# A change to a kernel

A Trainium2 kernel in raw Bass. Each change is traced through the code before it is run; then its result is given, and at the end why.

## The inputs

From the reference program:

~~~python
D_MODEL = 1024
BATCH = 1
SEQ = 1024
DEPTH = 2
GRID_W = 64
CTX_LEN = 256
CONV_WIDTH = 3
D_CONV = 512
N_DIFF_HEADS = 4
DIFF_QK_DIM = 64
DIFF_V_DIM = 128
D_ATTN = N_DIFF_HEADS * DIFF_V_DIM
N_FOURIER_GROUPS = 8
FOURIER_GROUP = D_MODEL // N_FOURIER_GROUPS
D_FF = 4 * D_MODEL
Q_BLOCK = 128
ROPE_BASE = 10000.0
LN_EPS = 1e-6
SUBLN_EPS = 1e-5
DEEPNORM_ALPHA = (2.0 * DEPTH) ** 0.25
DEEPNORM_BETA = (8.0 * DEPTH) ** -0.25
N_EVEN = (DEPTH + 1) // 2
N_ODD = DEPTH // 2
COL_CONV = 3 * D_CONV
COL_Q = N_DIFF_HEADS * 2 * DIFF_QK_DIM
COL_K = N_DIFF_HEADS * 2 * DIFF_QK_DIM
COL_V = D_ATTN
Q0 = COL_CONV
K0 = Q0 + COL_Q
V0 = K0 + COL_K
D_IN = V0 + COL_V
DEPTH_2 = 1
N_META = 16
D_MIX = D_MODEL
D_POOL = D_MIX // 4
POOL_WINDOWS = (2, 4, 8, 16)
POOL_GROUPS = len(POOL_WINDOWS)
POOL_GW = D_POOL // POOL_GROUPS
D_CONV_2 = D_MIX // 4
CONV_K = 31
D_RNN = D_MIX - D_POOL - D_CONV_2
RG_HEADS = 8
RG_HD = D_RNN // RG_HEADS
RG_CONV_K = 4
RG_C = 8.0
D_FF_2 = 4 * D_MODEL
def setup_inputs(seed=0):
    out = dict(first_inputs(seed))
    for name, value in second_inputs(seed + 1).items():
        if name != "x":
            out[name + "_2"] = value
    return out
def setup_inputs(seed=0):
    import zlib
    import numpy as np
    out = dict(_drawn_inputs(seed))
    spreads = {}
    factors = {'ctx': 4.651,
     'ada_b': 4.2,
     'lambda_qk': 8.0,
     'subln_g': 8.0,
     'convb_dw_b_2': 6.079,
     'convb_ln_g_2': 3.813,
     'convb_ln_b_2': 8.0,
     'rg_b_a_2': 31.682,
     'rg_b_x_2': 8.0,
     'pool_scale_2': 3.05}
    for name, (base, spread) in spreads.items():
        noise = np.random.default_rng([zlib.crc32(name.encode()), seed]).standard_normal(out[name].shape)
        drawn = base * np.exp(spread * noise) if base else spread * noise
        out[name] = __import__('jax').numpy.asarray(drawn.astype(out[name].dtype))
    for name, factor in factors.items():
        out[name] = (out[name] * factor).astype(out[name].dtype)
    return out
~~~

## The kernel

This version passes the check below. Parts that the changes do not touch are left out, as marked.

~~~python
import math
from contextlib import ExitStack
import numpy as np
import concourse.bass as bass
from concourse import mybir
P = 128
F32 = mybir.dt.float32
F32R = mybir.dt.float32r
ALU = mybir.AluOpType
ACT = mybir.ActivationFunctionType
AX_X = mybir.AxisListType.X
T = 1024
D = 1024
TT = T // P
KT = D // P
CH = 512
NCH = T // CH
TPC = CH // P
# ... lines 19 to 28 left out
DEPTH = 2
ALPHA = (2.0 * DEPTH) ** 0.25
# ... lines 31 to 47 left out
    start, at, groups = {}, 0, []
# ... lines 49 to 58 left out
class Signal:
# ... lines 60 to 62 left out
    def inc(self, *key):
        self.count += self.step
        if key and key in self.value and self.value[key] != self.count:
            raise ValueError(f"{self.sem} {key} is signalled twice or in another order")
        self.value[key] = self.count
        return self.sem, self.step
    def also(self, *key):
        self.value[key] = self.count
    def at(self, *key):
        if key not in self.value and not self.of.counting:
            raise KeyError(f"{self.sem} {key}")
        return self.sem, self.value.get(key, 0)
# ... lines 75 to 78 left out
        self.engine, self.seen = engine, {}
    def wait_ge(self, sem, value):
        if value > self.seen.get(id(sem), 0):
            self.seen[id(sem)] = value
            self.engine.wait_ge(sem, value)
# ... lines 84 to 106 left out
    def __init__(self, pieces, after=None, gate=None, zero=False, size=UNIT, ada=None, att=None):
        self.pieces, self.after, self.gate, self.zero = pieces, after, gate, zero
        self.size, self.ada, self.att = size, ada, att
        self.spot, self.before, self.left_by = None, [], ()
class Kernel:
# ... lines 112 to 129 left out
    def place(self, name, at, shape, dtype=F32):
        return self.nc.alloc_sbuf_tensor_at(name, shape, dtype, offset=self.base + at)
    def allocate(self):
        self.base = (self.nc.sbuf_base + 31) // 32 * 32
        self.col_at, self.col_groups, n_cols = vector_columns()
        at = 0
# ... lines 136 to 207 left out
        self.XF = place("XF", u_at + 32 * KB, [P, TT, D])
        fold = [P, KT, TPC, P]
# ... lines 210 to 252 left out
        self.dve_done, self.zeroed, self.dve_hat = s("dve_done"), s("zeroed"), s("dve_hat")
        self.dve_gained, self.folded = s("dve_gained"), s("folded")
        self.ident_ok, self.pool_gained = s("ident_ok"), s("pool_gained")
        self.pool_step, self.pool_done, self.att_lo = s("pool_step"), s("pool_done"), s("att_lo")
# ... lines 257 to 267 left out
        self.row_g_in, self.row_b_in, self.meta_in = d("row_g_in"), d("row_b_in"), d("meta_in")
        self.gelu_out, self.gelu_back = [d(f"gelu_out{i}") for i in range(3)], [d(f"gelu_back{i}") for i in range(4)]
    def columns(self, name, i=0, n=1):
        at = self.col_at[name] + i
# ... lines 272 to 276 left out
    def plan_units(self):
# ... lines 278 to 318 left out
        def queries(h):
            for half in range(2):
                units.append(Unit(twice(self.d_q, h, 0, half * CH, CH, 0) + twice(self.d_q, h, 1, half * CH, CH, CH),
                                  after=both("q", h), att=("q", h, half)))
        for h in range(HEADS):
# ... lines 324 to 328 left out
            units.append(Unit(twice(self.d_kc, h, 0, 0, CTX, 0) + twice(self.d_kc, h, 1, 0, CTX, CTX) +
                              [(lambda r, h=h: self.V[h % 2][:, T:KEYS].rearrange("p (k n) -> p k n", k=CTT),
                                v[:, TT:TT + CTT, :])],
                              after=[("kc", h), ("v", TT), ("v", TT + 1)], att=("x", h, 0)))
            units.append(Unit([(lambda r: r[:, 0:T].rearrange("p (k n) -> p k n", k=TT), v[:, 0:TT, :])],
                              after=[("v", t) for t in range(TT)], att=("v", h, 0)))
# ... lines 335 to 371 left out
        order, blk_first = {}, {}
# ... lines 373 to 386 left out
        self.first, at = {}, 0
# ... lines 388 to 455 left out
        name, blk, what, j = u.spot
# ... lines 457 to 473 left out
        u.before = [("product", (name, blk - 1), "6")] if blk and (what, j) == ("u", 1) else left[hi] + (left[lo] if early else [])
# ... lines 475 to 506 left out
    on = Waits(sp)
    a, at = k.a, 0
# ... lines 509 to 531 left out
def act_weights(k, act, on, s):
    u, n = k.split[s], k.split[s].size
    if u.gate:
        on.wait_ge(*k.gated_ok.at(s))
    else:
        on.wait_ge(*k.landed(u))
    k.wait_left(on, u.before)
    act_hi(k, act, on, u.hi[:, 0:n], u.raw[:, 0:n], "w", s)
def dve_weights(k, dve, on, s):
    u, n = k.split[s], k.split[s].size
    on.wait_ge(*k.landed(u))
    if u.gate:
        on.wait_ge(*k.gate_ok.at(*u.gate))
        dve.tensor_tensor(u.raw, u.raw, k.row_gate[:], ALU.mult).then_inc(*k.gated_ok.inc(s))
        k.gated_ok.also("gate", *u.gate)
    k.wait_left(on, u.before)
    dve_lo(k, dve, on, u.lo[:, 0:n], u.raw[:, 0:n], u.hi[:, 0:n], "w", s)
    for v in k.beside.get(s, ()):
        dve_ada(k, dve, on, v, (k.row_g, k.row_b)[v.ada[1] % 2][:])
def act_ada_load(k, act, on, u, stage):
    name, blk = stage
    e = u.n % (2 * FB)
    before = {4: 0, 5: 1, 6: 4, 7: 6}
# ... lines 555 to 561 left out
def dve_ada(k, dve, on, u, acc):
# ... lines 563 to 565 left out
    if i == 0:
# ... lines 567 to 571 left out
        elif layer == 1:
            on.wait_ge(*k.ada_summed.at(0, 5))
            on.wait_ge(*k.pool_gained.at("post0", TT - 3))
            on.wait_ge(*k.dve_gained.at("post0", TT - 1))
        dve.tensor_scalar(acc, u.raw, c, None, ALU.mult).then_inc(*k.ada_x_ok.inc(layer, part, i))
    else:
        on.wait_ge(*k.ada_x_ok.at(layer, part, i - 1))
        dve.scalar_tensor_tensor(acc, u.raw, c, acc, ALU.mult, ALU.add).then_inc(*k.ada_x_ok.inc(layer, part, i))
# ... lines 580 to 586 left out
def dve_mod(k, dve, on, layer, part, conds=1):
# ... lines 588 to 613 left out
def act_gate_row(k, act, on, layer, which):
    on.wait_ge(*k.gate_turned.at(layer, which, KT - 1))
    if which == 1:
        on.wait_ge(*k.gated_ok.at("gate", layer, 0))
    elif layer == 1:
        on.wait_ge(*k.gated_ok.at("gate", 0, 1))
    for i in range(2):
        m = act.copy(k.row_gate[:, i * CH:(i + 1) * CH], k.bank("gate", layer, which, i))
    m.then_inc(*k.gate_ok.inc(layer, which))
# ... lines 623 to 636 left out
def act_root(k, act, on, rows, *key):
    s = k.small[0:rows, k.smalls.of(*key), :]
    on.wait_ge(*k.measured.at(*key))
    act.activation(s[:, 14:15], s[:, 13:14], ACT.Sqrt, bias=k.eps[0:rows, 0:1]).then_inc(*k.rooted.inc(*key))
def dve_scale(k, dve, on, rows, rms, *key):
    s = k.small[0:rows, k.smalls.of(*key), :]
    on.wait_ge(*k.rooted.at(*key))
    m = dve.reciprocal(s[:, 15:16], s[:, 14:15])
    if not rms:
        m.then_inc(*k.step.inc())
        on.wait_ge(*k.step.now())
        m = dve.tensor_scalar(s[:, 14:15], s[:, 12:13], s[:, 15:16], -1.0, ALU.mult, ALU.mult)
    m.then_inc(*k.scaled.inc(*key))
# ... lines 650 to 694 left out
def act_start(k, act, on):
# ... lines 696 to 701 left out
    def hat(t):
        src, dst, _ = token_tile(k, t)
        act_root(k, act, on, P, "x", t)
        scale, bias = scale_bias(k, P, False, "x", t)
        on.wait_ge(*k.scaled.at("x", t))
        act.activation(dst, src, ACT.Identity, bias=bias, scale=scale).then_inc(*k.hat_ok.inc("x", t))
        load(t + 3)
# ... lines 709 to 720 left out
def dve_start(k, dve, on):
# ... lines 722 to 725 left out
    at = 0
# ... lines 727 to 736 left out
    dve.tensor_reduce(k.lam[:, 0:2], pairs, AX_X, ALU.add).then_inc(*k.lam_ok.inc("sums"))
# ... lines 738 to 740 left out
    dve.tensor_scalar(k.lam[:, 4:5], k.lam[:, 4:5], -LAM_INIT, None, ALU.add).then_inc(*k.lam_ok.inc())
    def hat(t):
        src, _, landed = token_tile(k, t)
        on.wait_ge(*landed.at("in"))
        dve_measure(k, dve, on, src, P, D, False, "x", t)
        dve_scale(k, dve, on, P, False, "x", t)
    def mod(part):
        on.wait_ge(*k.ada_taken.at(0, part, KT - 1))
        for half in range(2):
# ... lines 750 to 760 left out
def pe_turn_chunk(k, pe, on, stage, c, src, ready, groups=range(KT)):
# ... lines 762 to 777 left out
def dve_turn_chunk(k, dve, on, stage, c, between=None):
# ... lines 779 to 867 left out
    scale, shift = (lambda i: k.mod[:, 0, 8 + i:9 + i]), (lambda i: k.mod[:, 0, i:i + 1])
# ... lines 869 to 924 left out
def dve_project(k, dve, on):
    swap = [(i + 16) % 32 for i in range(32)]
    sw, xcos = k.temp[3], k.temp[4]
    def rope(what, h, c):
# ... lines 929 to 939 left out
        dve.tensor_tensor(st[:], sw[:], xcos[:], ALU.add).then_inc(*k.dve_done.inc(what, h, c))
# ... lines 941 to 964 left out
    for i in range(4):
        cv = k.cv[i % 2]
        for part in range(3):
# ... lines 968 to 980 left out
            if part == 1:
# ... lines 982 to 985 left out
                for tap in (1, 2):
                    on.wait_ge(*k.step.now())
                    dve.scalar_tensor_tensor(cv[:], k.gv[:, tap:tap + T], w[tap], cv[:], ALU.mult, ALU.add).then_inc(
# ... lines 989 to 1036 left out
        last = act.copy(k.Q_hi[:, :, i * CH:(i + 1) * CH], u.raw[:].rearrange("p (c n) -> p c n", c=2))
    elif what == "k":
        last = act.copy(KK[:, i, 0:T], u.raw[:])
    else:
        last = act.copy(KK[:, :, T:KEYS], u.raw[:, 0:2 * CTX].rearrange("p (c n) -> p c n", c=2))
# ... lines 1042 to 1050 left out
        last = engine.tensor_tensor(k.Q_lo[:, :, s], u.raw[:].rearrange("p (c n) -> p c n", c=2),
                                    k.Q_hi[:, :, s].bitcast(F32), ALU.subtract)
    elif what == "k":
        last = engine.tensor_tensor(KK[low, i, 0:T], u.raw[low, :], KK[low, i, 0:T].bitcast(F32), ALU.subtract)
    else:
        last = engine.tensor_tensor(KK[low, :, T:KEYS], u.raw[low, 0:2 * CTX].rearrange("p (c n) -> p c n", c=2),
                                    KK[low, :, T:KEYS].bitcast(F32), ALU.subtract)
# ... lines 1058 to 1182 left out
def dve_attention(k, dve, on):
# ... lines 1184 to 1190 left out
    for i in range(len(STEPS) + 4):
# ... lines 1192 to 1199 left out
        if 0 <= i - 1 < len(STEPS):
# ... lines 1201 to 1205 left out
            dve.reciprocal(sm[:, 4:6], sm[:, 2:4]).then_inc(*k.scaled.inc("sum", i - 1))
            on.wait_ge(*k.scaled.at("sum", i - 1))
# ... lines 1208 to 1210 left out
            dve.scalar_tensor_tensor(p0[:], p1[:], sm[:, 6:7], p0[:], ALU.mult, ALU.add).then_inc(
# ... lines 1212 to 1245 left out
def pe_down_tile(k, pe, on, stage, tt, units, operands, ready, slots=(None, None)):
# ... lines 1247 to 1251 left out
        for half in range(2):
# ... lines 1253 to 1260 left out
    for tt in range(2):
        for half in range(2):
# ... lines 1263 to 1265 left out
        for tt in range(2):
# ... lines 1267 to 1275 left out
    for half in range(2):
# ... lines 1277 to 1285 left out
def pe_conv_tile(k, pe, on, tt, slots=(None, None)):
# ... lines 1287 to 1297 left out
    for tt in range(TT):
        if tt in (2, 4):
# ... lines 1300 to 1307 left out
    for tt in range(TT):
# ... lines 1309 to 1327 left out
    for tt in range(TT):
        act_boundary(k, act, on, BOUNDARY[0], tt)
def dve_mix_out(k, dve, on):
# ... lines 1331 to 1341 left out
    for tt in range(TT):
        if tt in (3, 5):
# ... lines 1344 to 1350 left out
        dve_down_tile(k, dve, on, "mix0", tt, ALPHA, ready)
    for n in range(5, 9):
        dve_weights(k, dve, on, k.first["mix"] + n)
    ready = lambda tt: on.wait_ge(*k.h_added.at("mix0", tt, 1))
# ... lines 1355 to 1364 stand in the diff
        if self.from_u and tt < TPC:
            return k.XHall[:, tt, :]
# ... lines 1367 to 1370 left out
        return self.from_u and tt in ((5,) if self.rows else (5, 7))
    def hat(self, k, tt):
        return (k.dve_hat if self.on_vector(tt) else k.hat_ok).at(self.name, tt)
# ... lines 1374 to 1380 stand in the diff
        elif not self.from_u:
            on.wait_ge(*k.up_done.at(self.down, FB - 1, 0 if self.fourier and tt < TPC else NCH - 1))
        elif self.name == "post0":
            on.wait_ge(*k.lo.at("u", "heads", 1, HEADS - 1))
        elif self.name == "post2":
# ... lines 1386 to 1404 left out
BOUNDARY = [
# ... lines 1406 to 1411 left out
def pe_boundary(k, pe, on, b, tt):
    if tt == (TT - 2 if b.from_u else TT - 3) and not b.fourier:
        pe_turn_chunk(k, pe, on, b.name, 0, [b.place(k, t) for t in range(TPC)], lambda t: on.wait_ge(*b.hat(k, t)))
def pe_boundary_rest(k, pe, on, b):
    pe_turn_chunk(k, pe, on, b.name, 1, [b.place(k, t) for t in range(TPC, TT)], lambda t: on.wait_ge(*b.hat(k, t)))
def act_hat(k, act, on, b, t):
    if not b.on_vector(t):
        b.place_free(k, on, t)
        scale, bias = scale_bias(k, P, b.rms, b.name, "pre", t)
        on.wait_ge(*k.scaled.at(b.name, "pre", t))
        act.activation(b.place(k, t), k.H[:, t, :], ACT.Identity, bias=bias, scale=scale).then_inc(
            *k.hat_ok.inc(b.name, t))
def act_normed(k, act, on, b, t):
    h = k.H[:, t, :]
    scale, bias = scale_bias(k, P, False, b.name, "post", t)
    on.wait_ge(*k.scaled.at(b.name, "post", t))
    act.activation(h, h, ACT.Identity, bias=bias, scale=scale).then_inc(*k.normed.inc(b.name, t))
def act_last_tile(k, act, on, b, n):
    def roots(which, *tiles):
        for t in tiles:
            act_root(k, act, on, P, b.name, which, t)
    def hats(*tiles):
        for t in tiles:
            act_hat(k, act, on, b, t)
    def units(n):
        for s in b.late_units(k, n):
            act_weights(k, act, on, s)
    if n < TPC:
        roots("post", n)
# ... lines 1441 to 1473 stand in the diff
    if n == TT - 1:
        roots("pre", 5)
        hats(5)
        units(1)
        roots("pre", 6)
        hats(6)
        units(2)
        roots("pre", 7)
        hats(7)
# ... lines 1483 to 1490 stand in the diff
    def turn(n):
        new, old = (n, n - 2) if b.rows else (-1, n)
        if 0 <= new < TT:
            act_root(k, act, on, P, b.name, "post", new)
        if 0 <= old < TT:
            act_root(k, act, on, P, b.name, "pre", old)
# ... lines 1497 to 1525 left out
def dve_gain(k, dve, on, b, t):
    h = k.H[:, t, :]
    mean, scale = k.small[:, k.smalls.of(b.name, "post", t), 12:13], scale_bias(k, P, True, b.name, "post", t)[0]
    on.wait_ge(*k.scaled.at(b.name, "post", t))
    on.wait_ge(*k.row_g_in.at(b.name))
    on.wait_ge(*k.row_b_in.at(b.name))
    dve.scalar_tensor_tensor(h, h, mean, k.row_g[:], ALU.subtract, ALU.mult).then_inc(*k.step.inc())
    on.wait_ge(*k.step.now())
    dve.scalar_tensor_tensor(h, h, scale, k.row_b[:], ALU.mult, ALU.add).then_inc(*k.dve_gained.inc(b.name, t))
def dve_norm_measure(k, dve, on, b, which, t):
    if which == "pre":
        on.wait_ge(*b.gained(k, t))
    else:
# ... lines 1539 to 1545 stand in the diff
    def units(n):
        for s in b.late_units(k, n):
            dve_weights(k, dve, on, s)
    measure("post", n)
    if n < TPC:
        if n >= 2:
            measure("pre", n - 2)
        scale("post", n)
        if n >= 2:
# ... lines 1555 to 1587 stand in the diff
        dve_gain(k, dve, on, b, 6)
    else:
        measure("pre", 5)
        scale("post", 7)
        scale("pre", 5)
        dve_gain(k, dve, on, b, 7)
        units(1)
        measure("pre", 6)
        scale("pre", 6)
        units(2)
# ... lines 1598 to 1603 stand in the diff
def dve_boundary(k, dve, on, b, tt):
    def gain(t):
        dve_gain(k, dve, on, b, t)
    def measure(which, t):
        dve_norm_measure(k, dve, on, b, which, t)
    def scale(which, t):
        dve_norm_scale(k, dve, on, b, which, t)
    def hat(t):
        if b.held_back(t) and b.on_vector(t):
            s, bias = scale_bias(k, P, b.rms, b.name, "pre", t)
            b.place_free(k, on, t)
            on.wait_ge(*k.scaled.at(b.name, "pre", t))
            dve.tensor_scalar(b.place(k, t), k.H[:, t, :], s, bias, ALU.mult, ALU.add).then_inc(*k.dve_hat.inc(b.name, t))
# ... lines 1617 to 1654 left out
    hat(TT - 1)
# ... lines 1656 to 1658 left out
def pool_rows(k, pool, b):
    layer, which = b.rows
# ... lines 1661 to 1667 stand in the diff
        on.wait_ge(*k.row_b_in.at(b.name))
        pool.tensor_tensor(h, h, k.row_g[:], ALU.mult).then_inc(*k.pool_step.inc())
        on.wait_ge(*k.pool_step.now())
        pool.tensor_tensor(h, h, k.row_b[:], ALU.add).then_inc(*k.pool_gained.inc(b.name, t))
# ... lines 1672 to 1705 left out
FIRST_HALF_AT = 6
def unit_after(k, name, blk, j):
# ... lines 1708 to 1737 stand in the diff
    W_hi, W_lo = (x.rearrange("p (k m) -> p k m", k=KT) for x in (u.hi, u.lo))
    on.wait_ge(*k.lo.at("w", u.s))
# ... lines 1740 to 1747 left out
    at = k.banks.n
# ... lines 1749 to 1775 left out
    name, blk = stage
# ... lines 1777 to 1792 left out
    name, blk = stage
# ... lines 1794 to 1802 left out
    name, blk = stage
# ... lines 1804 to 1818 left out
    at = ADA_LANDS[e]
# ... lines 1820 to 1823 left out
    name, blk = stage
# ... lines 1825 to 1829 left out
        act_ada_load(k, act, on, u, stage)
def dve_ada_parts(k, dve, on, stage, q):
# ... lines 1832 to 1849 stand in the diff
            on.wait_ge(*k.up_done.at(stage, i, c))
            act.activation(k.temp[t][:], k.bank("up", stage, i, c), ACT.Relu).then_inc(*k.relu_done.inc(stage, i, c))
            square = k.act_page[:, FB + i if last else i, c]
            on.wait_ge(*k.relu_done.at(stage, i, c))
            act.activation(square, k.temp[t][:], ACT.Square).then_inc(*k.squared.inc(stage, i, c))
            on.wait_ge(*k.squared.at(stage, i, c))
            if last:
                act_hi(k, act, on, k.A_hi[:, i, c * CH:(c + 1) * CH], k.act_page[:, FB + i, c], "a", stage, i, c)
            elif c == 0:
                for u in ada_at(k, stage, q, {4: (2, 3)}):
                    on.wait_ge(*k.ada_x_ok.at(*u.ada))
                act_hi(k, act, on, act_part(k, "12"[i // 2], 0)[:, i % 2, :], k.act_page[:, i, 0], "a", stage, i)
            act_behind_tile(k, act, on, stage, q)
        if not last:
            for p in ("6", "7", "5", "4", "3"):
                act_high_parts(k, act, on, stage, p, True)
                act_high_parts(k, act, on, stage, p, False)
# ... lines 1867 to 1872 stand in the diff
                act_weights(k, act, on, unit_after(k, name, blk, 1))
            after(tt)
def dve_fold(k, dve, on, stage, j):
# ... lines 1876 to 1879 left out
    dve.tensor_tensor(total, a[:, j, 1], a[:, j + 2, 1], ALU.add).then_inc(*k.folded.inc(stage, "5", j))
# ... lines 1881 to 1889 left out
def dve_quarter_tile(k, dve, on, stage, p, t, alpha, ready):
    rows, cols = QUARTER[p]
    tt = rows * TPC + t
# ... lines 1893 to 1900 left out
    if alpha == 1.0:
        m = dve.tensor_tensor(h, h, acc, ALU.add)
    else:
# ... lines 1904 to 1913 stand in the diff
        last = blk == BLOCKS - 1
        if blk == 0 and before.rows:
            on.wait_ge(*k.pool_gained.at(before.name, TT - 3))
            on.wait_ge(*k.dve_gained.at(before.name, TT - 1))
        for q, (i, c) in enumerate(up_order(blk)):
            if blk == 0 and (i, c) == (FB - 1, 0):
                dve_boundary_rest(k, dve, on, before)
# ... lines 1921 to 1929 stand in the diff
            if last:
                s = slice(c * CH, (c + 1) * CH)
                dve_lo(k, dve, on, k.A_lo[:, i, s], square, k.A_hi[:, i, s], "a", stage, i, c)
            elif c == 0:
# ... lines 1934 to 1942 left out
        if not last:
            if blk:
                ready = lambda tt: on.wait_ge(*k.h_added.at((name, blk - 1), "3", TPC - 1))
            else:
                ready = lambda tt: on.wait_ge(*before.hat(k, tt))
            on.wait_ge(*k.pool_folded.at(stage, "4"))
            dve_lo(k, dve, on, weight_part(k, "6", 1), weight_sum(k, "6"), weight_part(k, "6", 0), "weight", stage, "6")
            for p in PRODUCTS:
# ... lines 1951 to 1953 left out
                        dve_low_acts(k, dve, on, stage, LOW_AT[p, t])
                if p == "7":
# ... lines 1956 to 1961 stand in the diff
                dve_weights(k, dve, on, unit_after(k, name, blk, 1))
            last_tile(tt)
def pool_products(k, pool, on, name, gate):
    for blk in range(BLOCKS - 1):
# ... lines 1966 to 1993 left out
ODD_TILES, EVEN_TILES = 4, 2
# ... lines 1995 to 2001 left out
def act_odd_fold(k, act, on, t):
    on.wait_ge(*k.dve_done.at("odd fold", t))
    on.wait_ge(*k.up_done.at(("mlp0", BLOCKS - 1), FB - 1, NCH - 1))
# ... lines 2005 to 2011 stand in the diff
        on.wait_ge(*k.lo.at("fold", t - 2))
    on.wait_ge(*b.hat(k, t))
    on.wait_ge(*b.hat(k, t + ODD_TILES))
    temp = k.fold_temp[t % 2]
    dve.tensor_tensor(temp[:], k.XF[:, t, :], k.XF[:, t + ODD_TILES, :], ALU.subtract).then_inc(
# ... lines 2017 to 2027 stand in the diff
    for t in range(ODD_TILES):
        u = tables[t // 2]
        on.wait_ge(*k.lo.at("w", u.s))
        on.wait_ge(*k.lo.at("fold", t))
        at = t % 2 * CH
        for g in range(KT):
# ... lines 2034 to 2037 left out
            if t == ODD_TILES - 1:
                m.then_inc(*k.pe_done.inc("odd", g))
    for u in tables[0:2]:
        k.freed[u.s] = k.pe_done, ("odd", KT - 1)
    def evens(g):
        u = tables[2]
        on.wait_ge(*k.lo.at("w", u.s))
        on.wait_ge(*k.lo.at("even fold", 0, 0))
        b = k.banks.take(on, ("even", g), (k.dve_done, ("even", g)))
        for col, which in ((0, 1), (256, 0)):
# ... lines 2048 to 2053 left out
    def channels(g):
        u = tables[3]
        on.wait_ge(*k.lo.at("w", u.s))
        on.wait_ge(*k.lo.at("odd", g))
        on.wait_ge(*k.dve_done.at("even", g))
        for half in range(2):
# ... lines 2060 to 2079 left out
    for half in range(2):
# ... lines 2081 to 2085 left out
        for tt in range(TT):
# ... lines 2087 to 2105 left out
def act_fourier(k, act, on):
    on.wait_ge(*k.down_done.at(("mlp0", BLOCKS - 1), TT - 1, 1))
    for s in (2, 3):
        act_weights(k, act, on, k.first["table"] + s)
    for which, t, src in ((1, 1, 6), (0, 1, 7), (1, 0, 4), (0, 0, 5)):
        on.wait_ge(*k.dve_done.at("even fold", which, t))
        act_hi(k, act, on, even_fold(k, 0, 2 * which + t), groups(k.XF[:, src, :]), "even fold", which, t)
    on.wait_ge(*k.mod_ok.at(1, 1))
    def odds(g):
        on.wait_ge(*k.pe_done.at("odd", g))
        if g == 0:
            on.wait_ge(*k.lo.at("even fold", 0, 0))
        act.activation(k.odd_hi[:, g], k.bank("odd", g).rearrange("p (a n) -> p a n", a=2), ACT.Copy,
                       scale=k.mod[:, 1, 8 + g:9 + g]).then_inc(*k.hi.inc("odd", g))
# ... lines 2120 to 2128 left out
        for half in range(2):
# ... lines 2130 to 2132 left out
    at = k.first["fout"]
# ... lines 2134 to 2142 left out
    act_weights(k, act, on, at + 3)
    act_weights(k, act, on, at + 4)
    for s in range(at + 5, at + 9):
        act_weights(k, act, on, s)
    act_gate_row(k, act, on, 1, 1)
    for tt in range(TT):
# ... lines 2149 to 2159 stand in the diff
    dve.tensor_tensor(x[5], x[0], x[2], ALU.add).then_inc(*k.dve_done.inc("even fold", 0, 0))
    on.wait_ge(*k.dve_done.at("even fold", 0, 0))
    for t, first in ((1, 6), (0, 4)):
        for which, src in ((1, first), (0, first + 1)):
            dve_lo(k, dve, on, even_fold(k, 1, 2 * which + t), groups(x[src]), even_fold(k, 0, 2 * which + t),
                   "even fold", which, t)
# ... lines 2166 to 2173 left out
    def odds(g):
        on.wait_ge(*k.hi.at("odd", g))
        dve.scalar_tensor_tensor(k.odd_lo[:, g], k.bank("odd", g).rearrange("p (a n) -> p a n", a=2),
                                 k.mod[:, 1, 8 + g:9 + g], k.odd_hi[:, g].bitcast(F32), ALU.mult,
                                 ALU.subtract).then_inc(*k.lo.inc("odd", g))
    def evens(g):
        scale = k.mod[:, 1, 8 + g:9 + g]
# ... lines 2181 to 2183 left out
        dve.scalar_tensor_tensor(first, ends, scale, k.shift_sum[:, g, :], ALU.mult, ALU.add).then_inc(*k.step.inc())
# ... lines 2185 to 2193 left out
        for half in range(2):
# ... lines 2195 to 2198 left out
    at = k.first["fout"]
# ... lines 2200 to 2210 left out
    for half in range(2):
        if half:
            ready = lambda tt: on.wait_ge(*k.h_added.at("fout0", tt, 1))
        else:
            ready = lambda tt: on.wait_ge(*BOUNDARY[1].hat(k, tt))
        for tt in range(TT):
            if not half and tt == TT - 2:
                dve_gate_row(k, dve, on, 1, 1)
            dve_down_tile(k, dve, on, f"fout{half}", tt, 1.0 if half else ALPHA, ready)
            if half:
                dve_boundary(k, dve, on, BOUNDARY[2], tt)
        for s in range(at + 5, at + 9) if not half else ():
            dve_weights(k, dve, on, s)
def pool_fourier(k, pool, on):
    pool_folds(k, pool, on)
    on.wait_ge(*k.dve_gained.at("post1", TT - 1))
    pool_rows(k, pool, BOUNDARY[2])
    pool_boundary(k, pool, on, BOUNDARY[2])
def pool_mix_out(k, pool, on):
    on.wait_ge(*k.ada_summed.at(0, 4))
    on.wait_ge(*k.ada_summed.at(0, 5))
    pool_rows(k, pool, BOUNDARY[0])
    pool_boundary(k, pool, on, BOUNDARY[0])
def pool_mlp0(k, pool, on):
    pool_products(k, pool, on, "mlp0", (0, 1))
    on.wait_ge(*k.product_done(("mlp0", BLOCKS - 2), "5"))
# ... lines 2237 to 2239 left out
def pool_mlp1(k, pool, on):
    pool_products(k, pool, on, "mlp1", (1, 1))
    on.wait_ge(*k.product_done(("mlp1", BLOCKS - 2), "5"))
    on.wait_ge(*k.pool_gained.at("post2", TT - 3))
    on.wait_ge(*k.dve_gained.at("post2", TT - 1))
# ... lines 2245 to 2371 left out
    for which in range(2):
        for c, at, size in RG_PARTS:
# ... lines 2374 to 2384 left out
    for tt in range(TT):
        if tt in GATES_AT:
# ... lines 2387 to 2390 left out
    for tt in range(TT):
# ... lines 2392 to 2394 left out
def act_mixers(k, act, on):
    b = BOUNDARY[3]
    at = k.first["in2"]
# ... lines 2398 to 2400 left out
    scale, bias = scale_bias(k, META, True, "meta")
# ... lines 2402 to 2416 left out
    for m, c in IN2_ORDER:
# ... lines 2418 to 2420 left out
        if (m, c) == (3, 0):
            act_boundary_rest(k, act, on, b)
            on.wait_ge(*k.gated_ok.at(k.first["mlp1"] + 63))
            on.wait_ge(*k.pool_gained.at(b.name, TT - 3))
# ... lines 2425 to 2480 left out
def act_rg(k, act, on, what, j):
# ... lines 2482 to 2486 left out
        for c, at, size in RG_PARTS:
# ... lines 2488 to 2490 left out
        for which, dst, bias in ((0, w_r, "rg_b_a_2"), (1, w_t, "rg_b_x_2")):
# ... lines 2492 to 2499 left out
        act.activation(w_a, w_r, ACT.Exp, scale=k.softplus[:, 5, j:j + 1]).then_inc(*k.act_done.inc("exp", j))
        act.activation(w_t, w_r, ACT.Tanh, scale=k.softplus[:, 6, j:j + 1]).then_inc(*k.act_done.inc("tanh", j))
        on.wait_ge(*k.act_done.at("tanh", j))
        act.activation(w_r, w_a, ACT.Square).then_inc(*k.act_done.inc("a", j))
    elif what == "root":
        on.wait_ge(*k.dve_done.at("root", j))
# ... lines 2506 to 2512 left out
    at = k.first["out2"]
# ... lines 2514 to 2527 left out
    for tt in range(TT):
        act_boundary(k, act, on, BOUNDARY[4], tt)
def dve_mixers(k, dve, on):
    b = BOUNDARY[3]
    at = k.first["in2"]
# ... lines 2533 to 2578 left out
    for m, c in IN2_ORDER:
# ... lines 2580 to 2588 left out
        if (m, c) == (3, 0):
# ... lines 2590 to 2593 left out
            on.wait_ge(*k.pool_gained.at(b.name, TT - 3))
            on.wait_ge(*k.dve_gained.at(b.name, TT - 1))
# ... lines 2596 to 2618 left out
        for tap, g in taps(m):
            src, dst, w = k.gated[g], k.dw[g], k.columns("convb_dw_w_2", 2 * tap + g)
            if tap == 0:
                for of in (0, 1, -1):
                    on.wait_ge(*k.dve_done.at("in2", 2 + g, of))
                dve.tensor_scalar(dst[:, 0:T], src[:, 0:T], w, k.columns("convb_dw_b_2", g), ALU.mult,
                                  ALU.add).then_inc(*k.dve_done.inc("tap", 0, g))
                continue
            on.wait_ge(*k.dve_done.at("tap", tap - 1, g))
            dve.scalar_tensor_tensor(dst[:, 0:T], src[:, tap:tap + T], w, dst[:, 0:T], ALU.mult, ALU.add).then_inc(
# ... lines 2629 to 2665 left out
def dve_rg(k, dve, on, what, j):
# ... lines 2667 to 2669 left out
        for c, at, size in RG_PARTS:
# ... lines 2671 to 2676 left out
    elif what == "root":
        on.wait_ge(*k.act_done.at("a", j))
        dve.scalar_tensor_tensor(w_r, w_r, 1.0, w_t, ALU.add, ALU.mult).then_inc(*k.dve_done.inc("root", j))
    else:
# ... lines 2681 to 2684 left out
        dve.tensor_tensor_scan(w_r, w_a, xc[:], 0.0, ALU.mult, ALU.add).then_inc(*k.step.inc())
# ... lines 2686 to 2693 left out
def dve_out2(k, dve, on):
    at = k.first["out2"]
# ... lines 2696 to 2698 left out
    for tt in range(TT):
# ... lines 2700 to 2703 left out
        dve_down_tile(k, dve, on, "out20", tt, 1.0, lambda tt: on.wait_ge(*BOUNDARY[3].hat(k, tt)))
# ... lines 2705 to 2708 left out
    for tt in range(TT):
        dve_down_tile(k, dve, on, "out21", tt, 1.0, lambda tt: on.wait_ge(*k.h_added.at("out20", tt, 1)))
        dve_boundary(k, dve, on, BOUNDARY[4], tt)
def pool_mixers(k, pool, on):
    on.wait_ge(*k.down_done.at(BOUNDARY[3].down, TT - 1, 1))
# ... lines 2714 to 2722 left out
    for j in range(4):
        on.wait_ge(*k.dve_done.at("root", j))
# ... lines 2725 to 2739 left out
    scale, bias = scale_bias(k, P, True, "final", tt)
# ... lines 2741 to 2757 left out
    for tt in range(TT):
        on.wait_ge(*k.dve_done.at("final", tt))
        pool.dma_start(out[:, tt, :], k.H[:, tt, :]).then_inc(*k.h_pool[tt].inc("out"))
    for tt in range(TT):
        on.wait_ge(*k.h_pool[tt].at("out"))
def tensor_program(k, pe):
    on = Waits(pe)
# ... lines 2765 to 2773 left out
    pe_mlp(k, pe, on, "mlp2", BOUNDARY[4], None)
def scalar_program(k, act):
    on = Waits(act)
    act_start(k, act, on)
# ... lines 2778 to 2785 stand in the diff
    act_mixers(k, act, on)
    act_out2(k, act, on)
    act_mlp(k, act, on, "mlp2", BOUNDARY[4], None, lambda tt: act_finish(k, act, on, tt))
def vector_program(k, dve):
    on = Waits(dve)
    dve_start(k, dve, on)
# ... lines 2792 to 2799 stand in the diff
    dve_mixers(k, dve, on)
    dve_out2(k, dve, on)
    dve_mlp(k, dve, on, "mlp2", BOUNDARY[4], None, 1.0, lambda tt: dve_finish(k, dve, on, tt))
def gpsimd_program(k, pool):
    on = Waits(pool)
# ... lines 2805 to 2843 left out
def dft_tables():
# ... lines 2845 to 2847 left out
    odd = 2 * np.arange(CH // 2) + 1
    tiles = [np.concatenate([np.cos(angles(t, odd)), np.sin(angles(t, odd))], 1) for t in range(4)]
# ... lines 2850 to 2877 left out
~~~

## The check

Each version is built for the chip and then run in the instruction-level simulator with its race detector on. The run must end, and the outputs must be finite and agree with the reference within bounds. A version can fail by a data race, a semaphore race, a deadlock, NaN or inf, wrong values, a read of memory that it has not written, or a refusal by the build. The simulator fills memory that was never written with NaN and refuses most reads of bytes that still belong to an earlier tile.

## Change 1, to the kernel above

~~~diff
--- before.py
+++ after.py
@@ -1355,10 +1355,14 @@
     for tt in range(TT):
         dve_down_tile(k, dve, on, "mix1", tt, 1.0, ready)
         dve_boundary(k, dve, on, BOUNDARY[0], tt)
+FOLD_ORDER = (0, 4, 1, 5, 2, 6, 3, 7)
 class Boundary:
     def __init__(self, name, down, rows, rms, scale, shift, from_u, fourier=False):
         self.name, self.down, self.rows, self.rms = name, down, rows, rms
         self.scale, self.shift, self.from_u, self.fourier = scale, shift, from_u, fourier
+        self.order = FOLD_ORDER if fourier else tuple(range(TT))
+    def by_pool(self, tt):
+        return tt in self.order[:TT - 1 if self.fourier else TT - 2]
     def place(self, k, tt):
         if self.fourier:
             return k.XF[:, tt, :]
@@ -1374,7 +1378,7 @@
     def gained(self, k, tt):
         if not self.rows:
             return k.h_added.at(self.down, tt, 1)
-        return (k.pool_gained if tt < TT - 2 else k.dve_gained).at(self.name, tt)
+        return (k.pool_gained if self.by_pool(tt) else k.dve_gained).at(self.name, tt)
     def place_free(self, k, on, tt):
         if self.held_back(tt):
             on.wait_ge(*k.down_done.at(self.down, TT - 1, 1))
@@ -1441,33 +1445,15 @@
         if n >= 2:
             roots("pre", n - 2)
         act_normed(k, act, on, b, n)
-        if n >= 2 and b.fourier:
-            hats(n - 2)
         return
-    if n == TPC and not b.fourier:
+    if n == TPC:
         hats(0, 1, 2, 3)
-    if n == TT - 3 and not b.fourier:
+    if n == TT - 3:
         act_turn_chunk(k, act, on, b.name, 0, lambda i: b.scale(k, i), lambda i: b.shift(k, i),
                        lambda: b.u_free(k, on, 0))
     roots("post", n)
     if n < TT - 2:
         act_normed(k, act, on, b, n)
-    if b.fourier:
-        if n == TT - 2:
-            roots("pre", 4)
-            hats(4)
-            act_odd_fold(k, act, on, 0)
-            roots("pre", 5)
-            hats(5)
-        if n == TT - 1:
-            act_odd_fold(k, act, on, 1)
-            roots("pre", 6)
-            hats(6)
-            act_odd_fold(k, act, on, 2)
-            roots("pre", 7)
-            hats(7)
-            act_odd_fold(k, act, on, 3)
-        return
     if n == TT - 2:
         roots("pre", 4)
         hats(4)
@@ -1483,8 +1469,28 @@
         units(3)
 def act_first_half_rest(k, act, on, b, t):
     act_root(k, act, on, P, b.name, "pre", t)
-    if b.fourier:
-        act_hat(k, act, on, b, t)
+def act_fold_tile(k, act, on, b, n):
+    root = lambda which, at: act_root(k, act, on, P, b.name, which, b.order[at])
+    hat = lambda at: act_hat(k, act, on, b, b.order[at])
+    if n == TT - 1:
+        root("pre", 5)
+        root("post", 7)
+        hat(5)
+        act_odd_fold(k, act, on, 2)
+        root("pre", 6)
+        root("pre", 7)
+        hat(6)
+        hat(7)
+        act_odd_fold(k, act, on, 3)
+        return
+    root("post", n)
+    if n in (4, 6):
+        act_odd_fold(k, act, on, n // 2 - 2)
+    if n >= 2:
+        root("pre", n - 2)
+    act_normed(k, act, on, b, b.order[n])
+    if n >= 2:
+        hat(n - 2)
 def act_boundary(k, act, on, b, tt):
     def hat(t):
         act_hat(k, act, on, b, t)
@@ -1539,7 +1545,7 @@
         on.wait_ge(*k.h_added.at(b.down, t, 1))
     dve_measure(k, dve, on, k.H[:, t, :], P, D, b.rms if which == "pre" else False, b.name, which, t)
 def dve_norm_scale(k, dve, on, b, which, t):
-    dve_scale(k, dve, on, P, b.rms if which == "pre" else t >= TT - 2, b.name, which, t)
+    dve_scale(k, dve, on, P, b.rms if which == "pre" else not b.by_pool(t), b.name, which, t)
 def dve_last_tile(k, dve, on, b, n):
     measure = lambda which, t: dve_norm_measure(k, dve, on, b, which, t)
     scale = lambda which, t: dve_norm_scale(k, dve, on, b, which, t)
@@ -1555,33 +1561,11 @@
             scale("pre", n - 2)
         return
     if n < TT - 2:
-        if n == TT - 3 and not b.fourier:
+        if n == TT - 3:
             dve_turn_chunk(k, dve, on, b.name, 0)
         scale("post", n)
         return
-    if b.fourier and n == TT - 2:
-        measure("pre", 4)
-        scale("post", 6)
-        scale("pre", 4)
-        measure("pre", 5)
-        dve_odd_fold(k, dve, on, 0)
-        scale("pre", 5)
-        dve_gain(k, dve, on, b, 6)
-        dve_odd_low(k, dve, on, 0)
-    elif b.fourier:
-        dve_odd_fold(k, dve, on, 1)
-        scale("post", 7)
-        measure("pre", 6)
-        dve_gain(k, dve, on, b, 7)
-        scale("pre", 6)
-        dve_odd_low(k, dve, on, 1)
-        dve_odd_fold(k, dve, on, 2)
-        measure("pre", 7)
-        scale("pre", 7)
-        dve_odd_low(k, dve, on, 2)
-        dve_odd_fold(k, dve, on, 3)
-        dve_odd_low(k, dve, on, 3)
-    elif n == TT - 2:
+    if n == TT - 2:
         measure("pre", 4)
         scale("post", 6)
         scale("pre", 4)
@@ -1598,6 +1582,38 @@
         measure("pre", 7)
         scale("pre", 7)
         units(3)
+def dve_fold_tile(k, dve, on, b, n, add):
+    measure = lambda which, at: dve_norm_measure(k, dve, on, b, which, b.order[at])
+    scale = lambda which, at: dve_norm_scale(k, dve, on, b, which, b.order[at])
+    if n == TT - 1:
+        measure("pre", 5)
+        add(b.order[n])
+        measure("post", 7)
+        scale("pre", 5)
+        scale("post", 7)
+        dve_gain(k, dve, on, b, b.order[7])
+        dve_odd_fold(k, dve, on, 2)
+        measure("pre", 6)
+        measure("pre", 7)
+        scale("pre", 6)
+        scale("pre", 7)
+        dve_odd_low(k, dve, on, 2)
+        dve_fold_sum(k, dve, on, 1)
+        dve_odd_fold(k, dve, on, 3)
+        dve_fold_sum(k, dve, on, 2)
+        dve_odd_low(k, dve, on, 3)
+        return
+    add(b.order[n])
+    measure("post", n)
+    if n in (4, 6):
+        dve_odd_fold(k, dve, on, n // 2 - 2)
+    if n >= 2:
+        measure("pre", n - 2)
+    scale("post", n)
+    if n >= 2:
+        scale("pre", n - 2)
+    if n in (4, 6):
+        dve_odd_low(k, dve, on, n // 2 - 2)
 def dve_first_half_rest(k, dve, on, b, t):
     dve_norm_measure(k, dve, on, b, "pre", t)
     dve_norm_scale(k, dve, on, b, "pre", t)
@@ -1661,7 +1677,7 @@
     pool.dma_start(k.row_g[:], k.a["ln_g"][layer, which].partition_broadcast(P)).then_inc(*k.row_g_in.inc(b.name))
     pool.dma_start(k.row_b[:], k.a["ln_b"][layer, which].partition_broadcast(P)).then_inc(*k.row_b_in.inc(b.name))
 def pool_boundary(k, pool, on, b):
-    for t in range(TT - 2):
+    for t in b.order[:TT - 1 if b.fourier else TT - 2]:
         h = k.H[:, t, :]
         on.wait_ge(*k.normed.at(b.name, t))
         on.wait_ge(*k.row_g_in.at(b.name))
@@ -1708,30 +1724,31 @@
     at = k.first[name] + 2 * FB * (blk + 1) + j
     return at if at < len(k.split) else None
 def pe_mlp(k, pe, on, name, before, after):
+    folds = after is not None and after.fourier
     for blk in range(BLOCKS):
         stage = (name, blk)
         ups = [mlp_unit(k, name, blk, "u", j) for j in range(FB)]
         downs = [mlp_unit(k, name, blk, "d", j) for j in range(FB)]
         last = blk == BLOCKS - 1
-        def tiles(half):
-            for tt in range(half * TPC, (half + 1) * TPC):
+        def tiles(order):
+            for n, tt in enumerate(order):
                 pe_down_tile(k, pe, on, stage, tt, downs, lambda j, tt: a_operands(k, j, tt),
                              lambda j, tt: on.wait_ge(*k.lo.at("a", stage, j, tt // TPC)))
-                if name == "mlp0" and tt == 1:
+                if name == "mlp0" and n == 1:
                     pe_gate_row(k, pe, on, 1, 0)
                 if after:
                     pe_boundary(k, pe, on, after, tt)
         for q, (i, c) in enumerate(up_order(blk)):
             if blk == 0 and (i, c) == (FB - 1, 0):
                 pe_boundary_rest(k, pe, on, before)
-            if last and q == FIRST_HALF_AT:
-                tiles(0)
+            if last and q == FIRST_HALF_AT and not folds:
+                tiles(range(TPC))
             pe_up_tile(k, pe, on, stage, ups[i], i, c, before if blk == 0 else None)
             k.freed[ups[i].s] = k.up_done, (stage, i, c)
             if name == "mlp0" and blk >= 2 and q == 0:
                 pe_ada_sum(k, pe, on, 1, blk - 2, k.row_b)
         if last:
-            tiles(1)
+            tiles(after.order if folds else range(TPC, TT))
         else:
             pe_products(k, pe, on, stage)
 def pe_up_tile(k, pe, on, stage, u, i, c, before):
@@ -1832,18 +1849,17 @@
     for u in ada_at(k, stage, q, ADA_SUM_AT):
         dve_ada(k, dve, on, u, k.row_b[:])
 def act_mlp(k, act, on, name, before, behind, after):
+    folds = behind is not None and behind.fourier
     for blk in range(BLOCKS):
         stage = (name, blk)
         last = blk == BLOCKS - 1
         for q, (i, c) in enumerate(up_order(blk)):
             if blk == 0 and (i, c) == (FB - 1, 0):
                 act_boundary_rest(k, act, on, before)
-            if last and q == FIRST_HALF_AT:
+            if last and q == FIRST_HALF_AT and not folds:
                 for tt in range(TPC):
-                    if name == "mlp0" and tt == 2:
-                        act_gate_row(k, act, on, 1, 0)
                     after(tt)
-            if last and q >= FIRST_HALF_AT and behind:
+            if last and q >= FIRST_HALF_AT and behind and not folds:
                 act_first_half_rest(k, act, on, behind, q - FIRST_HALF_AT + 2)
             act_ada_parts(k, act, on, stage, q)
             t = k.act_temp.take(on, (stage, i, c), (k.squared, (stage, i, c)))
@@ -1867,6 +1883,14 @@
                 if p == "7":
                     act_ada_parts(k, act, on, stage, 2 * FB)
             act_weights(k, act, on, unit_after(k, name, blk, 1))
+            continue
+        if folds:
+            for n in range(TT):
+                if n == 2:
+                    act_gate_row(k, act, on, 1, 0)
+                if n == TABLE_AT:
+                    act_weights(k, act, on, unit_after(k, name, blk, 1))
+                act_fold_tile(k, act, on, behind, n)
             continue
         for tt in range(TPC, TT):
             if tt == TPC + 1 and behind:
@@ -1904,10 +1928,14 @@
         m = dve.scalar_tensor_tensor(h, h, alpha, acc, ALU.mult, ALU.add)
     m.then_inc(*k.h_added.inc(stage, p, t))
 LOW_AT = {("1", 1): "6", ("2", 1): "7", ("6", 0): "5", ("6", 2): "4", ("7", 0): "3"}
+TABLE_AT = 3
 def dve_mlp(k, dve, on, name, before, behind, alpha, after):
-    def last_tile(tt):
+    folds = behind is not None and behind.fourier
+    def add(tt):
         dve_down_tile(k, dve, on, (name, BLOCKS - 1), tt, 1.0,
                       lambda tt: on.wait_ge(*k.h_added.at((name, BLOCKS - 2), "3", TPC - 1)))
+    def last_tile(tt):
+        add(tt)
         after(tt)
     for blk in range(BLOCKS):
         stage = (name, blk)
@@ -1921,9 +1949,9 @@
             if last and q == FIRST_HALF_AT:
                 if name == "mlp0":
                     dve_gate_row(k, dve, on, 1, 0)
-                for tt in range(TPC):
+                for tt in range(0 if folds else TPC):
                     last_tile(tt)
-            if last and q >= FIRST_HALF_AT and behind:
+            if last and q >= FIRST_HALF_AT and behind and not folds:
                 dve_first_half_rest(k, dve, on, behind, q - FIRST_HALF_AT + 2)
             square = k.act_page[:, FB + i if last else i, c]
             on.wait_ge(*k.squared.at(stage, i, c))
@@ -1956,6 +1984,12 @@
                     dve_ada_parts(k, dve, on, stage, 2 * FB)
                 if p == "4":
                     dve_weights(k, dve, on, unit_after(k, name, blk, 1))
+            continue
+        if folds:
+            for n in range(TT):
+                if n == TABLE_AT:
+                    dve_weights(k, dve, on, unit_after(k, name, blk, 1))
+                dve_fold_tile(k, dve, on, behind, n, add)
             continue
         for tt in range(TPC, TT):
             if tt == TPC + 1 and behind:
@@ -2005,7 +2039,7 @@
     act_hi(k, act, on, odd_fold(k, 0, t), groups(k.fold_temp[t % 2][:]), "fold", t)
 def dve_odd_fold(k, dve, on, t):
     b = BOUNDARY[1]
-    if t == 0:
+    if t < 2:
         on.wait_ge(*k.lo.at("a", ("mlp0", BLOCKS - 1), FB - 1, NCH - 1))
         on.wait_ge(*k.gate_turned.at(1, 0, KT - 1))
     if t >= 2:
@@ -2017,11 +2051,14 @@
         *k.dve_done.inc("odd fold", t))
 def dve_odd_low(k, dve, on, t):
     dve_lo(k, dve, on, odd_fold(k, 1, t), groups(k.fold_temp[t % 2][:]), odd_fold(k, 0, t), "fold", t)
+def dve_fold_sum(k, dve, on, t):
+    on.wait_ge(*k.dve_done.at("odd fold", t))
+    dve.tensor_tensor(k.XF[:, t, :], k.XF[:, t, :], k.XF[:, t + ODD_TILES, :], ALU.add).then_inc(
+        *k.dve_done.inc("sum", t))
 def pool_folds(k, pool, on):
-    for t in range(2):
-        on.wait_ge(*k.dve_done.at("odd fold", t))
-        pool.tensor_tensor(k.XF[:, t, :], k.XF[:, t, :], k.XF[:, t + ODD_TILES, :], ALU.add).then_inc(
-            *k.pool_done.inc("sum", t))
+    on.wait_ge(*k.dve_done.at("odd fold", 2))
+    pool.tensor_tensor(k.XF[:, 0, :], k.XF[:, 0, :], k.XF[:, ODD_TILES, :], ALU.add).then_inc(
+        *k.pool_done.inc("sum", 0))
 def pe_fourier(k, pe, on):
     tables = [k.unit("table", i) for i in range(4)]
     banks = []
@@ -2149,11 +2186,9 @@
         act_boundary(k, act, on, BOUNDARY[2], tt)
 def dve_fourier(k, dve, on):
     x = [k.XF[:, t, :] for t in range(TT)]
-    for t in (3, 2):
-        on.wait_ge(*k.dve_done.at("odd fold", t))
-        dve.tensor_tensor(x[t], x[t], x[t + ODD_TILES], ALU.add).then_inc(*k.dve_done.inc("sum", t))
-    on.wait_ge(*k.pool_done.at("sum", 1))
-    on.wait_ge(*k.dve_done.at("sum", 2))
+    dve_fold_sum(k, dve, on, 3)
+    on.wait_ge(*k.pool_done.at("sum", 0))
+    on.wait_ge(*k.dve_done.at("sum", 3))
     dve.tensor_tensor(x[6], x[1], x[3], ALU.subtract).then_inc(*k.dve_done.inc("even fold", 1, 1))
     dve.tensor_tensor(x[7], x[1], x[3], ALU.add).then_inc(*k.dve_done.inc("even fold", 0, 1))
     dve.tensor_tensor(x[4], x[0], x[2], ALU.subtract).then_inc(*k.dve_done.inc("even fold", 1, 0))
@@ -2778,8 +2813,7 @@
     act_project(k, act, on)
     act_attention(k, act, on)
     act_mix_out(k, act, on)
-    act_mlp(k, act, on, "mlp0", BOUNDARY[0], BOUNDARY[1],
-            lambda tt: act_last_tile(k, act, on, BOUNDARY[1], tt))
+    act_mlp(k, act, on, "mlp0", BOUNDARY[0], BOUNDARY[1], None)
     act_fourier(k, act, on)
     act_mlp(k, act, on, "mlp1", BOUNDARY[2], BOUNDARY[3],
             lambda tt: act_last_tile(k, act, on, BOUNDARY[3], tt))
@@ -2792,8 +2826,7 @@
     dve_project(k, dve, on)
     dve_attention(k, dve, on)
     dve_mix_out(k, dve, on)
-    dve_mlp(k, dve, on, "mlp0", BOUNDARY[0], BOUNDARY[1], ALPHA,
-            lambda tt: dve_last_tile(k, dve, on, BOUNDARY[1], tt))
+    dve_mlp(k, dve, on, "mlp0", BOUNDARY[0], BOUNDARY[1], ALPHA, None)
     dve_fourier(k, dve, on)
     dve_mlp(k, dve, on, "mlp1", BOUNDARY[2], BOUNDARY[3], ALPHA,
             lambda tt: dve_last_tile(k, dve, on, BOUNDARY[3], tt))
~~~

### Trace

1. Hunks in order.
- `FOLD_ORDER`, `order` and `by_pool` are added. On the Fourier boundary Pool gains seven tiles, 0,4,1,5,2,6,3, and Vector gains only tile 7.
- `gained` picks its semaphore through `by_pool`.
- `act_last_tile` and `act_first_half_rest` lose their Fourier arms; `act_fold_tile` is new.
- `dve_norm_scale` uses `by_pool`; `dve_last_tile` loses its Fourier arms; `dve_fold_tile` is new.
- `pool_boundary` walks `b.order`.
- `pe_mlp`, `act_mlp` and `dve_mlp` move all eight last down tiles after the up products. The gate row sits at n of 1 and 2, the table unit at n = 3.
- `dve_odd_fold` takes its two opening waits for t < 2. `dve_fold_sum` is new on Vector.
- `pool_folds` does only sum 0, after odd fold 2. `dve_fourier` does sum 3.
- The program calls pass `None` for `after`.

2. Are the new names safe for the other boundaries? Their `order` is 0..7, `by_pool` is tt < 6, and `pool_boundary` takes the first six. These match the old constants. In Scalar and Vector `after` is `None` only for mlp0, where `folds` is true, so it is never called: in the first half `range(0 if folds else TPC)` is empty in Vector and the Scalar loop is guarded by `not folds`, and in both the `if folds` arm ends in `continue` before the loop over `range(TPC, TT)`.

3. Do the three engines agree at n = 0, 1 and 2? PE produces tiles 0 and 4, then the gate row, then tile 1. Vector adds, measures post n and scales post n. Scalar roots and normalises. At n = 2, Vector measures pre of tile 0, which needs `pool_gained` for tile 0; Pool gets it from `normed` of tile 0, issued at n = 0. Scalar's gate row at n = 2 needs `gate_turned`, made by PE after n = 1, and Vector's part stands at `q == FIRST_HALF_AT`. No cycle shows.

4. Middle trip, n = 4 (tile 2). Vector measures post 4, then runs odd fold 0, which needs hats of tiles 0 and 4. Those are positions 0 and 1, issued by Scalar at n = 2 and n = 3. Vector then measures and scales before `dve_odd_low(0)`, which needs Scalar's high half. Scalar issues that after only `root("post", 4)`, whose measure is already done. At n = 6 odd fold 1 needs tiles 1 and 5, positions 2 and 3, with hats issued at n = 4 and 5. This closes too.

5. Last trip, n = 7. Vector: measure pre at position 5 (tile 6), add tile 7, measure post, scale both, gain 7, odd fold 2, then measure pre at positions 6 and 7. Scalar: root pre 5, root post 7, hat 5, odd fold 2, roots 6 and 7, hats, odd fold 3. Odd fold 2 needs tiles 2 and 6, positions 4 and 5; hat 4 came at n = 6 and hat 5 comes before Scalar's odd fold 2. Vector issues scale 6 and 7 before low 2, as Scalar's hats need. No deadlock.

6. Are the sums ordered against the even folds? Sum 1 follows low 2, sum 2 follows odd fold 3, sum 3 opens `dve_fourier`. Each waits for its own odd fold, which had read `x[t]`. Waiting for `dve_done` "sum" 3 covers sums 1 and 2 on the same counter, so rewriting `x[5]`, `x[6]` and `x[7]` is safe. `x[4]` and `x[0]` wait for Pool's sum 0. The wait inside `dve_fold_sum` also shows that the code guards a write after a read even on one engine.

7. Does the reordering overwrite A or weights that the remaining down tiles still read? Odd fold 0 now runs with tiles 5, 6, 3 and 7 possibly pending, two in each half. The visible waits are `lo` of "a", `gate_turned` and `up_done`. The addresses of `odd_fold` and `fold_temp` are left out, so this cannot be decided here.

8. Row buffers. `pool_fourier` runs `pool_folds`, waits for `dve_gained.at("post1", TT - 1)`, then calls `pool_rows`, whose DMAs overwrite `row_g` and `row_b`. `pool_rows` receives no `on` and cannot wait through it. Which reads of the old rows must be over? Vector's gain of tile 7 is covered by the wait. Pool's own reads end with position 6, tile 3: `pool.tensor_tensor(h, h, k.row_b[:], ALU.add).then_inc(*k.pool_gained.inc(b.name, t))`. The multiply before it is waited for through `pool_step`, so `row_g` is covered. The add on `row_b` carries only `pool_gained`.

9. Who observes `pool_gained` of tile 3 before the DMA? Pool waits for odd fold 2, whose hats are tiles 2 and 6. Those depend on `pool_gained` of positions 4 and 5 only. `dve_gained` 7 stands earlier still on Vector. The first wait for tile 3 is `measure("pre", 6)`, after odd fold 2. So neither Pool wait implies that the tile-3 add is complete.

10. Was it covered before? Pool's last gain was tile 5, and the old `pool_folds` waited for odd fold 1, whose `b.hat(k, t + ODD_TILES)` is the hat of tile 5, made from its measured gain. That chain ordered the last `row_b` read before the DMA. The new fold order removes it.

11. Could Pool's queue order replace it? Between the add and the DMA stands sum 0, on other bytes and itself not waited for. The Trainium skill's GPSIMD Engine Reference says consecutive Pool instructions do not synchronise the eight cores: each starts the next when its own share ends, and only a completion semaphore gates. By that page, queue order alone does not show that every core has finished reading `row_b` when the DMA is issued. `pool_mlp1` likewise waits on Pool for `pool_gained.at("post2", TT - 3)`, its own counter. The question stays open to the failure: `row_b` is read by Pool and written by a DMA with nothing between them.

12. Weighing. Progress and the fold arithmetic hold in the printed lines, and the placement of the fold buffers is hidden. The missing edge on `row_b` is structural on every schedule, although in time the add will probably finish first, so values would likely be right while the detector objects. The forecast is a data race between Pool's tile-3 add and the post2 load of `row_b`. The doubt is whether the detector counts same-queue order towards a DMA.

Verdict before the run: it fails with a data race (chance of passing: 30 in 100).

### Result

The version failed with a data race.

~~~text
RaceCondition: Single-core race (core 0)
WRITE(row_b_84) without proper synchronization with prior op READ(row_b_84) which is Pool instruction #201, but this WRITE is only synchronized with Pool instructions through #200. The current op is SDMA packets on SWDGE queue 0 (qPoolDynamic) engines 0,1,2,3,4,5,6,7,8,9,10,11,12,13,14,15 (#55 on engine 0).
Prior Instruction I-26810 :  PL TensorTensor wait:S[pool_step]>=14 out=[dt.float32@H_79_set+3072:[[8192, 128], [1, 1024]]] in=[dt.float32@H_79_set+3072:[[8192, 128], [1, 1024]], dt.float32@row_b_84_set:[[1024, 128], [1, 1024]]] op=AluOpType.add  update:S[pool_gained]++1
Current Instruction I-26815 :  PL DMACopy out=[dt.float32@row_b_84_set:[[1024, 128], [1, 1024]]] in=[dt.float32@in_ln_b_dram_set+2048:[[0, 128], [1, 1024]]] queue=qPoolDynamic mode=Copy oob_is_err=True cce_op=AluOpType.bypass single_packet=False ant_dge_precooked=False  update:S[row_b_in]+=16
~~~

## Trying a fix

Step 9 found it. The message's READ is the tile-3 add (`H_79_set+3072`, `pool_gained`), Pool instruction #201; the WRITE is `pool_rows`' load of `row_b`, synchronized only through #200. The repair is to make Pool wait for that add's own count before `pool_rows`.

~~~diff
--- before.py
+++ after.py
@@ -2260,4 +2260,5 @@
     pool_folds(k, pool, on)
     on.wait_ge(*k.dve_gained.at("post1", TT - 1))
+    on.wait_ge(*k.pool_gained.at("post1", BOUNDARY[1].order[TT - 2]))
     pool_rows(k, pool, BOUNDARY[2])
     pool_boundary(k, pool, on, BOUNDARY[2])
~~~

`BOUNDARY[1].order[TT - 2]` is tile 3, the last tile Pool gains, so its `pool_gained` count covers every earlier read of `row_b` by Pool. The add is already issued before this wait and does not depend on anything after it, so no deadlock arises. `row_g` was already covered through `pool_step`. The remaining risk is a later fault that the race hid, in odd fold 3, the sums or left-out lines of the Fourier stage; a pass is still likelier. Chance of passing: 80 in 100.

The patched version passed the check.

The run confirms that a completion wait on Pool's tile-3 add ends the reported race and that no further fault shows under the check; the patched version was not run on a chip. The patch cures the fault: it adds only the missing edge before `pool_rows`, and keeps the seven-tile order and the moved sums. That the add is issued before the wait rests partly on left-out lines, and the passing run bears it out.

## Why change 1 failed

A DMA may overwrite a row buffer only after completion waits or an explicit drain, direct or through a chain, that cover every earlier compute read of it, even when Pool issues both; the message shows that the detector holds the kernel to this. Before the change, Pool's last gain was tile 5, and the wait for odd fold 1 covered it through that tile's hat. Whether the add is ever late enough to read new bytes is not run.

The trace in hindsight. Steps 8 and 9 decided the case, and step 10 names the lost protection correctly.

Step 7 is false in "tiles 5, 6, 3 and 7 possibly pending, two in each half". Odd fold 0 follows `add(b.order[n])` at n = 4, so tiles 0, 4, 1, 5 and 2 are added. Three are pending: 3 in the low half, 6 and 7 in the high half. Its doubt about buffer placement rested on left-out lines; the patched version passes, so the simulator has no objection there.

Step 12's "in time the add will probably finish first" is a guess, not run. Its doubt about same-queue order towards a DMA is settled by the message: the detector does not accept it.

To carry over. When a change moves or adds reads of a shared buffer, or changes the waits before its next load, recheck that completion waits or an explicit drain before that load cover every earlier compute read, directly or through a chain, including when Pool issues both the read and the DMA.
